# A change to a kernel

A Trainium2 kernel in raw Bass. Each change is traced through the code before it is run; then its result is given, and at the end why.

## The inputs

From the reference program:

~~~python
D_MODEL = 1024
BATCH = 1
SEQ = 512
DEPTH = 2
HEAD_DIM = 128
RET_HEADS = D_MODEL // (2 * HEAD_DIM)
RET_DK = HEAD_DIM
RET_DV = HEAD_DIM
HGRN_HEADS = D_MODEL // (2 * HEAD_DIM)
HGRN_DK = HEAD_DIM
HGRN_DV = HEAD_DIM
RET_WIDTH = RET_HEADS * RET_DV
HGRN_WIDTH = HGRN_HEADS * HGRN_DV
MIX_WIDTH = RET_WIDTH + HGRN_WIDTH
RET_QK_W = RET_HEADS * RET_DK
HGRN_QK_W = HGRN_HEADS * HGRN_DK
SPLIT_SIZES = (RET_QK_W, RET_QK_W, RET_WIDTH, RET_WIDTH,
               HGRN_QK_W, HGRN_QK_W, HGRN_WIDTH, HGRN_WIDTH)
IN_COLS = sum(SPLIT_SIZES)
D_FF = 2816
CONV_WIDTH = 3
CHUNK = 64
ROPE_BASE = 10000.0
EPS = 1e-6
N_MOD = 6
PLE_DIM = 256
HEAD_DIM_2 = 64
N_Q_HEADS = 16
N_KV_HEADS = 4
Q_PER_KV = N_Q_HEADS // N_KV_HEADS
WINDOW = 128
BLOCK = 128
ROPE_THETA = 10000.0
ATT_Q = N_Q_HEADS * HEAD_DIM_2
ATT_KV = N_KV_HEADS * HEAD_DIM_2
RW_HEADS = 16
RW_HEAD = 64
RW_DIM = RW_HEADS * RW_HEAD
DECAY_RANK = 64
ICLR_RANK = 64
GATE_RANK = 160
FFN_DIM = 2816
CONV_W = 3
def setup_inputs(seed=0):
    out = dict(first_inputs(seed))
    for name, value in second_inputs(seed + 1).items():
        if name != "x":
            out[name + "_2"] = value
    return out
def setup_inputs(seed=0):
    import zlib
    import numpy as np
    out = dict(_drawn_inputs(seed))
    spreads = {}
    factors = {'ret_norm_w': 6.259,
     'hgrn_norm_w': 5.295,
     'hgrn_lb_logits': 8.0,
     'norm2_w': 2.92,
     'conv_b': 8.0,
     'att_sinks_2': 4.739,
     'rw_gn_b_2': 4.947,
     'conv_b_2': 4.929}
    for name, (base, spread) in spreads.items():
        noise = np.random.default_rng([zlib.crc32(name.encode()), seed]).standard_normal(out[name].shape)
        drawn = base * np.exp(spread * noise) if base else spread * noise
        out[name] = __import__('jax').numpy.asarray(drawn.astype(out[name].dtype))
    for name, factor in factors.items():
        out[name] = (out[name] * factor).astype(out[name].dtype)
    return out
~~~

## The kernel

This version passes the check below. Parts that the changes do not touch are left out, as marked.

~~~python
from contextlib import ExitStack
import numpy as np
import concourse.bass as bass
from concourse import mybir
F32 = mybir.dt.float32
F32R = mybir.dt.float32r
I32 = mybir.dt.int32
ALU = mybir.AluOpType
ACT = mybir.ActivationFunctionType
AX = mybir.AxisListType
P = 128
D = 1024
S = 512
KD = D // P
DEPTH = 2
# ... lines 16 to 20 left out
class Steps:
    def __init__(self, eng, own):
        self.eng, self.own, self.count, self.last = eng, own, 0, None
    def do(self, ins, signal=None):
        if signal is None:
            self.count += 1
            signal = (self.own, self.count)
# ... lines 28 to 33 left out
class Stage:
    def __init__(self, run, ctx, tag):
        self.run, self.nc, self.ctx, self.tag, self.sems = run, run.nc, ctx, tag, []
        self.index = len(run.stages)
        run.stages.append(self)
# ... lines 39 to 43 left out
    def sem(self, name):
        s = self.nc.alloc_semaphore(name=f"{self.tag}_{name}")
        self.sems.append(s)
# ... lines 47 to 63 left out
class Ring:
# ... lines 65 to 71 left out
    def append(self, src, width, flush):
        size = 512 if width <= 512 else 1024
        self.at = -(-self.at // size) * size
        end = self.at + size - self.COLS
        before = sum(p[2] < end for p in self.pieces)
        self.pieces.append((src, width, self.at, before, flush))
        self.at += size
# ... lines 79 to 84 left out
        src, _, _, before, _ = self.pieces[n]
# ... lines 86 to 115 left out
def halved(units, count):
    out = [(i, src[:, 512 * h:512 * h + 512], 512, False) for h in range(2) for i, (src, _) in enumerate(units[:count])]
    out += [(i + count, src, width, i in (0, 2)) for i, (src, width) in enumerate(units[count:])]
# ... lines 119 to 121 left out
class Weights:
    def __init__(self, ring, stream):
        self.ring, self.hi, self.lo, self.base = ring, ring.hi, ring.lo, len(ring.pieces)
        self.widths, self.last = [], {}
        for i, (unit, src, width, flush) in enumerate(stream):
            ring.append(src, width, flush)
            self.widths.append(width)
            self.last[unit] = self.base + i + 1
        self.count = len(stream)
# ... lines 131 to 138 left out
    def first_pieces(self, st, count):
        self.ring.negate(st, self.base + count - 1)
    def released(self, st, used):
        own = self.ring.pieces[self.base:self.base + self.count]
        count = sum(before <= used for _, _, _, before, _ in own)
        if count:
            self.first_pieces(st, count)
# ... lines 146 to 150 left out
    def blocks(self, pe, out, hh, hl, k0=0, first=True, last=True, ready=None):
        s, ks = self.take(pe), self.widths[self.taken - 1] // P
        for k in range(ks):
            a = slice(s + k * P, s + (k + 1) * P)
            if ready is not None:
                ready(k0 + k)
            pe.matmul(out, self.hi[:, a], hh[:, k0 + k, :], start=first and k == 0, stop=False)
            pe.matmul(out, self.hi[:, a], hl[:, k0 + k, :], start=False, stop=False)
            mm = pe.matmul(out, self.lo[:, a], hh[:, k0 + k, :], start=False, stop=last and k == ks - 1)
            if k == ks - 1:
                mm.then_inc(self.ring.used, 1)
            yield k
    def project(self, pe, out, hh, hl, k0=0, first=True, last=True, between=None, ready=None):
        for k in self.blocks(pe, out, hh, hl, k0, first, last, ready):
            if between is not None:
                between(k)
    def project_tokens(self, pe, outs, hh, hl, u, cols, hi_ready=None, lo_ready=None, after=None):
        s = self.take(pe)
        nk = D // cols
        for j in range(nk):
# ... lines 171 to 179 left out
            for t, out in enumerate(outs):
                a = slice(t * P, (t + 1) * P)
                mm = pe.matmul(out, hl[:, k, a], self.hi[:, b], start=False, stop=k == KD - 1)
# ... lines 183 to 186 left out
    def project_group(self, pe, outs, hh, hl, edge):
        for h in range(2):
            at = [self.take(pe) for _ in outs]
            for j in range(4):
# ... lines 191 to 197 left out
                for s, out in zip(at, outs):
                    a = slice(s + j * P, s + (j + 1) * P)
                    mm = pe.matmul(out, self.hi[:, a], hl[:, k, :], start=False, stop=k == KD - 1)
                    if j == 3:
                        mm.then_inc(self.ring.used, 1)
class Edge:
# ... lines 204 to 261 left out
    def dve_norm(self, st, ahead=0):
        run = self.run
        for k in range(KD + 1):
            if ahead <= k < KD:
                self.dve_xn(st, k)
            if k:
                self.wait(st.eng, "h", k)
                st.do(st.eng.tensor_tensor(run.hl[:, k - 1, :], run.w[:, (k - 1) % 3, :],
# ... lines 270 to 295 left out
    def act_high(self, st, k, scale, after=0):
# ... lines 297 to 301 left out
    def dve_low(self, st, k, scale):
# ... lines 303 to 305 left out
        hh, x = run.hh[:, k, :].bitcast(F32), run.x[:, k, :]
        if scale is None:
            ins = st.eng.tensor_tensor(run.hl[:, k, :], x, hh, ALU.subtract)
        else:
            ins = st.eng.scalar_tensor_tensor(out=run.hl[:, k, :], in0=x, scalar=scale[:, k:k + 1], in1=hh,
                                              op0=ALU.mult, op1=ALU.subtract)
        st.do(ins, self.sig("lo", k + 1))
    def dve_again(self, st, scale):
        run = self.run
        for k in range(KD + 1):
# ... lines 316 to 319 left out
            if k:
                self.wait(st.eng, "hi", k)
                st.settle()
                st.do(st.eng.scalar_tensor_tensor(out=run.hl[:, k - 1, :], in0=run.w[:, (k - 1) % 3, :],
# ... lines 324 to 367 left out
RW = 1024
# ... lines 369 to 377 left out
A_AT, A_N = offsets(A_COLS)
# ... lines 379 to 381 left out
class RopeTables:
# ... lines 383 to 403 left out
    def dve_angles(self, st):
# ... lines 405 to 408 left out
        low = np.float32(two_pi - float(hi) - float(mid))
        for part in (hi, mid, low):
# ... lines 411 to 443 left out
        banks = run.banks
# ... lines 445 to 557 left out
def mixer_a(run, io, l, ws, edge, after, nxt):
    with ExitStack() as ctx:
        sc = Stage(run, ctx, f"ma{l}")
        x, banks, mods, par = run.x, run.banks, run.mods, run.par_a[:, l, :]
        hh, hl = run.hh, run.hl
# ... lines 563 to 593 left out
        p_free = sc.sem("p_free")
# ... lines 595 to 628 left out
        def _(act):
            st = Steps(act, own_a)
            def silu_parts(i, dst):
# ... lines 632 to 636 left out
                st.do(act.activation(sg[:, :], banks[i % 2][:, :], ACT.Tanh, scale=0.5), (p_free, i + 1))
# ... lines 638 to 714 left out
            for G in range(9):
                J = G - 1
                for u in range(3):
# ... lines 718 to 754 left out
                    elif G < 4:
# ... lines 756 to 758 left out
                        st.do(act.activation(raw[:, u, :], banks[i % 2][:, :], ACT.Copy), (p_free, i + 1))
# ... lines 760 to 762 left out
                    elif u == 0:
# ... lines 764 to 767 left out
                        st.do(act.activation(ez, banks[i % 2][:, :], ACT.Exp, scale=-1.0), (p_free, i + 1))
# ... lines 769 to 785 left out
        def _(pe):
# ... lines 787 to 792 left out
            for g in range(2):
                if g:
                    sc.enter(pe)
                for u in range(4):
                    ws.project_tokens(pe, [banks[b][:, :] for b in V_BANKS[g]], hh, hl, u, S,
# ... lines 798 to 881 left out
            for G in range(8):
                for u in range(3):
                    i = 3 * G + u
                    if i >= 2:
                        pe.wait_ge(p_free, i - 1)
# ... lines 887 to 889 left out
                    ws.project(pe, banks[i % 2][:, :], hh, hl, between=between)
# ... lines 891 to 895 left out
            early = [ws.blocks(pe, banks[b][:, :], mh, ml, k0=4 * half, first=half == 0, last=half == 1, ready=head_ready)
# ... lines 897 to 899 left out
            for n, unit in enumerate([0] * 4 + [1] * 4 + [2] * 4 + [3] * 2 + [4] * 2 + [5] * 2 + [3, 4, 5]):
                if n in last_jobs:
                    job(7, last_jobs[n])
                if n == 4:
                    pe.wait_ge(p_free, 24)
                next(early[unit])
# ... lines 906 to 908 left out
            for n in range(3, KD):
                after.wait(pe, "x", n - 2)
                ws.project(pe, banks[OUT_BANKS[n % 3]][:, :], mh, ml)
# ... lines 912 to 979 left out
        def forget(st, h, i):
            dve = st.eng
            dve.wait_ge(p_free, i + 1)
# ... lines 983 to 1046 left out
        def _(dve):
# ... lines 1048 to 1060 left out
            for G in range(9):
# ... lines 1062 to 1079 left out
                if G == 5:
                    dve.wait_ge(ada.used, ada.groups)
                    st.settle()
                    at, first, count = A_AT["ada_b"][0], 4 * groups[0], 4 * ada.groups
                    st.do(dve.tensor_tensor(mods[:, l, first:first + count], banks[7][:, 0:count],
                                            par[:, at + first:at + first + count], ALU.add), (mods_kept, 1))
# ... lines 1086 to 1138 left out
def ffn_a(run, io, l, ws, edge, after, nxt):
    with ExitStack() as ctx:
        sc = Stage(run, ctx, f"fa{l}")
        x, banks, mods, par = run.x, run.banks, run.mods, run.par_a[:, l, :]
        hh, hl = run.hh, run.hl
# ... lines 1144 to 1208 left out
        def _(pe):
            ws.project_group(pe, [banks[b][:, :] for b in (0, 2, 1, 3)], hh, hl, edge)
            sc.enter(pe)
            for j in range(2, KF):
                if j >= 3:
                    pe.wait_ge(a_made, j - 2)
                ws.project(pe, banks[A_BANKS[j % 3]][:, :], hh, hl)
                if j >= 3:
                    pe.wait_ge(v_free, j - 2)
                ws.project(pe, banks[V_BANKS[j % 3]][:, :], hh, hl)
# ... lines 1219 to 1223 left out
            for n in range(KD):
                if n >= 2:
                    after.wait(pe, "x", n - 1)
                for part in range(3):
                    ready = (lambda k: pe.wait_ge(lo_made, 2 * KD * (part // 2) + k + 1)) if n == 0 else None
                    ws.project(pe, banks[4 + n % 2][:, :], yh[part // 2], yl[part // 2], k0=KD * (part % 2),
# ... lines 1230 to 1295 left out
def down_units(w, l):
    out = []
    for n in range(KD):
        for k0 in range(0, KF, KD):
            k1 = min(k0 + KD, KF)
            out.append((w[l, n][:, k0 * P:k1 * P], (k1 - k0) * P))
    return out
PAIRS = 8
# ... lines 1304 to 1324 left out
def attention_b(run, io, l, ws, edge, again, nxt, mixed):
    with ExitStack() as ctx:
        sc = Stage(run, ctx, f"at{l}")
        half = run.eps[:, 3:4]
        banks, par = run.banks, run.par_b[:, l, :]
        hh, hl = run.hh, run.hl
# ... lines 1331 to 1343 left out
        p_free, v_used = sc.sem("p_free"), sc.sem("v_used")
# ... lines 1345 to 1356 left out
        def _(sp):
# ... lines 1358 to 1360 left out
            for nr in range(2 + KD):
                b = nr % 2
                sp.wait_ge(p_free, nr + 1)
# ... lines 1364 to 1368 left out
        def _(act):
# ... lines 1370 to 1402 left out
            for n in range(20):
# ... lines 1404 to 1410 left out
                if n < 12 and n not in (2, 3):
# ... lines 1412 to 1416 left out
                    st.do(act.activation(raw[:, b, :], bank_of(i)[:, :], ACT.Copy), (p_free, i + 1))
# ... lines 1418 to 1439 left out
        def _(pe):
# ... lines 1441 to 1483 left out
            for h in range(2):
                at = [ws.take(pe) for _ in range(3)]
                for j in range(4):
# ... lines 1487 to 1498 left out
                    for u in range(2):
                        a = slice(at[u] + j * P, at[u] + (j + 1) * P)
                        mm = pe.matmul(banks[u][:, :], ws.hi[:, a], hl[:, k, :], start=False, stop=k == KD - 1)
                        if j == 3:
                            mm.then_inc(ws.ring.used, 1)
                    for t in range(4):
                        a = slice(t * P, (t + 1) * P)
                        mm = pe.matmul(banks[2 + t][:, 0:256], hl[:, k, a], ws.hi[:, cols], start=False, stop=k == KD - 1)
# ... lines 1507 to 1510 left out
            for n in range(4, 20):
# ... lines 1512 to 1520 left out
                elif i >= 3:
                    pe.wait_ge(p_free, i - 2 if i < 5 else i - 1)
# ... lines 1523 to 1528 left out
                ws.project(pe, bank_of(i)[:, :], hh, hl, between=between)
            pe.wait_ge(ol_made, 8)
            pe.wait_ge(t_kept, 32)
            for m in range(8):
                if m >= 4:
                    pe.wait_ge(y_free, m - 3)
                ws.project(pe, banks[2 + m % 4][:, :], oh, ol)
# ... lines 1536 to 1628 left out
def rwkv_b(run, io, l, ws, again, nxt, y_all, y_hi, y_lo, gate):
    with ExitStack() as ctx:
        sc = Stage(run, ctx, f"rw{l}")
        half = run.eps[:, 3:4]
        banks, par = run.banks, run.par_b[:, l, :]
        hh, hl = run.hh, run.hl
# ... lines 1635 to 1643 left out
        wa, gd = sc.sb("wa", [P, S]), sc.sb("gd", [P, 2, S])
        lr, g2 = sc.sb("lr", [P, 2, P]), sc.sb("g2", [P, 2, 2, P])
        lm, im, cen = sc.sb("lm", [P, 3, C]), sc.sb("im", [P, 11, C], I32), sc.sb("cen", [P, P])
        ar, mk = ar + [sc.sb("ar1", [P, 2, S])], mk + [sc.sb("mk1", [P, NC, 2, C])]
        odd = [sc.sb(f"{n}1", [P, S]) for n in kinds[:-1]] + [run.rstd]
        mrb, xt, bt, ktt, vt = ([e[:, :], o[:, :]] for e, o in zip(even, odd))
        at_, rt = [t[:, 0, :] for t in ar], [t[:, 1, :] for t in ar]
        gg, bonus = sc.sb("gg", [P, 2, S]), sc.sb("bonus", [P, 2, S])
        halves = sc.sb("halves", [P, 20])
        ec = sc.sb("ec", [P, 2, NC])
        rhs, uu, state = sc.sb("rhs", [P, C]), sc.sb("uu", [P, C]), sc.sb("state", [P, C])
        bones = sc.sb("bones", [P, P])
        const_in, low_in, par_made = sc.sem("const_in"), [sc.sem("low_in0"), sc.sem("low_in1")], sc.sem("par_made")
        p_free, pd_free, pn_free = sc.sem("p_free"), sc.sem("pd_free"), sc.sem("pn_free")
        z_free, cen_made = sc.sem("z_free"), sc.sem("cen_made")
        wa_made, gd_made, lr_made, g_made = sc.sem("wa_made"), sc.sem("gd_made"), sc.sem("lr_made"), sc.sem("g_made")
        wsig, asig, b_made, c_made = sc.sem("wsig"), sc.sem("asig"), sc.sem("b_made"), sc.sem("c_made")
        enb_made, eb_made, ebm_made = sc.sem("enb_made"), sc.sem("eb_made"), sc.sem("ebm_made")
        sq_made, ssq_made, rn_made, rk_made = sc.sem("sq_made"), sc.sem("ssq_made"), sc.sem("rn_made"), sc.sem("rk_made")
        at_made, rt_made, bon_made = sc.sem("at_made"), sc.sem("rt_made"), sc.sem("bon_made")
        bbar_made, kbar_made = sc.sem("bbar_made"), sc.sem("kbar_made")
        f_made, f_free, tr_made = sc.sem("f_made"), sc.sem("f_free"), sc.sem("tr_made")
        k_made, b_free = sc.sem("k_made"), sc.sem("b_free")
        x_made, xt_made = sc.sem("x_made"), sc.sem("xt_made")
        ab_made, one_made = sc.sem("ab_made"), sc.sem("one_made")
        cx_made, cx_kept, xcx_made, xcxt_made = (sc.sem("cx_made"), sc.sem("cx_kept"), sc.sem("xcx_made"),
                                                 sc.sem("xcxt_made"))
        ch_made, ch_kept, y_kept = sc.sem("ch_made"), sc.sem("ch_kept"), sc.sem("y_kept")
        ysq_made, var_made, yr_made, y_done = (sc.sem("ysq_made"), sc.sem("var_made"), sc.sem("yr_made"),
                                               sc.sem("y_done"))
        g_free = sc.sem("g_free")
        own_a, own_v = sc.sem("own_a"), sc.sem("own_v")
        block = run.block
        LEVELS_ = len(INV_LEVELS)
# ... lines 1678 to 1684 stand in the diff
                      ("t2", p, 0, p_free), ("g", p, 1, p_free), ("bonus", p, 1, pd_free)]
        order += [("var", PAIRS - 2, 0, pn_free), ("var", PAIRS - 1, 1, pn_free)]
        place = {e[:2]: i for i, e in enumerate(order)}
        def read(name, p):
            i = place[name, p]
            who = order[i][3]
            return who, sum(e[3] is who for e in order[:i + 1])
        def bank(name, p):
            return banks[order[place[name, p]][2]]
        heads = (slice(0, C), slice(C, 2 * C))
        crossed = ((heads[0], heads[1]), (heads[1], heads[0]))
        def cut(c):
            return slice(c * C, (c + 1) * C)
        def chunks(ap):
            return ap.rearrange("p (c i) -> p c i", i=C)
        def each_chunk(mask):
            return mask.unsqueeze(1).broadcast_to([P, NC, C])
        def gate_bank(m):
            return banks[(2, 5, 3, 4)[m % 4]]
        def staged(f):
            q, i = (f - 3) // 3, (f - 3) % 3
            return f % 2 if f < 6 else (q + i // 2) % 2
        @block.sync
        def _(sp):
            sc.enter_and_clear(sp)
            sp.dma_start(lm[:, :, :], io["b_lm"]).then_inc(const_in, 16)
            sp.dma_start(im[:, :, :], io["b_im"]).then_inc(const_in, 16)
            sp.dma_start(bones[:, :], io["b_bones"]).then_inc(const_in, 16)
            sp.dma_start(reset, io["b_reset"]).then_inc(const_in, 16)
            for p in range(PAIRS):
                if p >= 2:
                    sp.wait_ge(g_made, p - 1)
                sp.dma_start(lr[:, p % 2, :], io["b_wlr"][l, p]).then_inc(low_in[p % 2], 16)
                sp.dma_start(g2[:, p % 2, :, :], io["b_wg2"][l, p]).then_inc(low_in[p % 2], 16)
            sc.leave(sp)
        @block.tensor
        def _(pe):
            def claim(name, p):
                i = place[name, p]
                for e in reversed(order[:i]):
                    if e[2] == order[i][2]:
                        pe.wait_ge(*read(*e[:2]))
                        break
                return bank(name, p)[:, :]
            def whole(name, p, lhs, rhs_, signal):
                pe.matmul(claim(name, p), lhs, rhs_, start=True, stop=True).then_inc(signal, 1)
# ... lines 1731 to 1738 left out
                        pe.wait_ge(xt_made, 6 * (p + 1))
                        pe.wait_ge(*read("t2", p))
                    for s_, o_ in crossed:
                        pe.matmul(banks[6][o_, 0:C], at_[b][s_, t], state[s_, :], start=True, stop=False)
                        mm = pe.matmul(banks[6][o_, 0:C], mk[b][s_, c, 0, :], vt[b][s_, t], start=False, stop=True)
                    mm.then_inc(ch_made, 1)
                    for s_ in heads:
                        pe.matmul(banks[7][s_, t], state[s_, :], rt[b][s_, t], start=True, stop=False)
                        pe.matmul(banks[7][s_, t], vt[b][s_, t], mk[b][s_, c, 1, :], start=False, stop=False)
                elif i % 3 == 1:
                    for s_, o_ in crossed:
                        mm = pe.matmul(banks[6][s_, C:2 * C], xt[b][o_, t], rhs[o_, :], start=True, stop=True)
                    mm.then_inc(ch_made, 1)
                else:
                    for s_ in heads:
                        mm = pe.matmul(banks[7][s_, t], uu[s_, :], mrb[b][s_, t], start=False, stop=True)
                    if c < NC - 1:
                        for s_ in heads:
                            pe.matmul(banks[6][s_, 2 * C:3 * C], bt[b][s_, t], uu[s_, :], start=True, stop=False)
                            mm = pe.matmul(banks[6][s_, 2 * C:3 * C], ktt[b][s_, t], vt[b][s_, t], start=False, stop=True)
                    mm.then_inc(ch_made, 1)
            def products(out, lhs, rhs_, signal):
                for c in range(NC):
                    for s_ in heads:
                        mm = pe.matmul(banks[out][s_, cut(c)], lhs[s_, cut(c)], rhs_[s_, cut(c)], start=True, stop=True)
                mm.then_inc(signal, 1)
            def decays(p):
                if p == 0:
                    pe.wait_ge(wa_made, 1)
                pe.wait_ge(low_in[p % 2], 32 * (p // 2 + 1))
                if p:
                    pe.wait_ge(f_free, 2 * p)
                    pe.wait_ge(x_made, 5 * p)
                whole("w", p, lr[0:64, p % 2, :], wa[0:64, :], lr_made)
# ... lines 1773 to 1789 stand in the diff
                if p == 0:
                    pe.wait_ge(gd_made, 2)
                out = claim("g", p)
                pe.matmul(out, g2[:, p % 2, 0, :], gd[:, 0, :], start=True, stop=False)
                pe.matmul(out, g2[:, p % 2, 1, :], gd[:, 1, :], start=False, stop=True).then_inc(g_made, 1)
            def scores(p):
                b = p % 2
                pe.wait_ge(rt_made, p + 1)
                pe.wait_ge(*read("w", p))
                if p:
                    pe.wait_ge(xt_made, 6 * p)
                if p >= 2:
                    pe.wait_ge(*read("var", p - 2))
                for c in range(NC):
                    for s_ in heads:
                        low = pe.matmul(banks[2][s_, cut(c)], a[s_, cut(c)], rt[b][s_, cut(c)], start=True, stop=True)
                    for s_, o_ in crossed:
                        up = pe.matmul(banks[4][o_, cut(c)], at_[b][s_, cut(c)], a[s_, cut(c)], start=True, stop=True)
                low.then_inc(f_made, 1)
                up.then_inc(f_made, 1)
            def scores_four(p, first, last):
                b = p % 2
                if first == 0:
                    pe.wait_ge(*read("a", p))
                    pe.wait_ge(*read("ssq", p))
                for c in range(first, last):
                    if c == 4:
                        pe.wait_ge(b_free, p + 1)
                    out = slice(c % 4 * P, (c % 4 + 1) * P)
                    for s_ in heads:
                        low = pe.matmul(banks[(5, 2)[c // 4]][s_, out], kt[s_, cut(c)], ar[b][s_, :, cut(c)], start=True,
                                        stop=True)
                    for s_, o_ in crossed:
                        up = pe.matmul(banks[3][o_, cut(c)], a[s_, cut(c)], at_[b][s_, cut(c)], start=True, stop=True)
                    if c % 4 == 3:
                        low.then_inc(k_made, 1)
                if last == NC:
                    up.then_inc(f_made, 1)
            def turned(p, j):
# ... lines 1829 to 1833 left out
                whole_bank = claim(f"t{j}", p)
# ... lines 1835 to 1843 left out
                pe.wait_ge(x_made, n + 1)
                if i:
                    pe.wait_ge(cx_kept, n)
                else:
                    pe.wait_ge(ab_made, p + 1)
                products(3, mabt, xx[p % 2], cx_made)
            def inverse(p, i):
                n = LEVELS_ * p + i
                pe.wait_ge(cx_kept, n + 1)
                pe.wait_ge(xt_made, 6 * p + i + 1)
                if i == 0:
                    pe.wait_ge(f_free, 2 * p + 1)
                products(5, xt[p % 2], pp, xcx_made)
            def inverse_t(p, i):
                pe.wait_ge(cx_kept, LEVELS_ * p + i + 1)
                pe.wait_ge(xt_made, 6 * p + i + 1)
                products(4, pp, xt[p % 2], xcxt_made)
            again.wait(pe, "lo", KD)
            for n in range(3):
                if n == 2:
                    sc.enter(pe)
                ws.project(pe, claim("low", n), hh, hl)
            for p in range(PAIRS):
                steps = iter(range(24))
                def chain_on():
                    if p:
                        chain(p - 1, next(steps))
                dense(p)
                chain_on()
                scores(p)
                chain_on()
                for first, last in ((0, 3), (3, 6), (6, 8)):
                    scores_four(p, first, last)
                    chain_on()
# ... lines 1878 to 1897 stand in the diff
                        inverse(p, i)
                    chain_on()
                    inverse_t(p, i)
                    chain_on()
                    if i == 2:
                        pe.wait_ge(rk_made, p + 1)
                        whole("bonus", p, bones[:, :], kp, bon_made)
                        chain_on()
            steps = iter(range(24))
            def last_chain(k):
                if k % 2:
                    chain(PAIRS - 1, next(steps))
            def last_var(k):
                if k == 5:
                    pe.wait_ge(ysq_made, PAIRS)
                    whole("var", PAIRS - 1, bones[:, :], yq[:, :], var_made)
            pe.wait_ge(f_free, 2 * PAIRS)
            pe.wait_ge(x_made, 5 * PAIRS)
            for m in range(KD):
                if m == 1:
                    pe.wait_ge(ysq_made, PAIRS - 1)
                    whole("var", PAIRS - 2, bones[:, :], yq[:, :], var_made)
                if m == 2:
                    pe.wait_ge(cx_kept, LEVELS_ * PAIRS)
                if m == 3:
                    pe.wait_ge(xt_made, 6 * PAIRS)
                if m >= 4:
                    pe.wait_ge(g_free, m - 3)
                ws.project(pe, gate_bank(m)[:, :], hh, hl,
                           between=last_chain if m < 6 else last_var if m == 6 else None)
            pe.wait_ge(*ws.done(first_gate + KD))
            pe.wait_ge(g_free, KD)
            pe.wait_ge(*read("var", PAIRS - 1))
            sc.leave(pe)
        @block.scalar
        def _(act):
# ... lines 1934 to 1937 left out
            def copy_out(name, p, f, n):
                act.wait_ge(*ws.done(n + 1))
                if 2 <= f < 6:
                    act.wait_ge(z_free, f - 1)
                elif f >= 6 and f % 3 < 2:
                    act.wait_ge(z_free, f)
                do(z[:, staged(f), 1:S + 1], bank(name, p)[:, :], ACT.Copy, signal=read(name, p))
# ... lines 1945 to 1954 left out
                do(yq[:, :], yq[:, :], ACT.Exp, scale=-0.5, signal=(yr_made, p + 1))
            sc.enter(act)
            act.wait_ge(par_made, 1)
            for n in range(3):
                ws.high(st, n + 1)
                copy_out("low", n, n, n)
            act.wait_ge(z_free, 1)
            do(wa[0:64, :], wa[0:64, :], ACT.Tanh, signal=(wa_made, 1))
            def decays(p):
                act.wait_ge(lr_made, 2 * p + 1)
                if p:
                    act.wait_ge(cx_made, 5 * p)
                st.settle()
                do(lw, bank("w", p)[:, :], ACT.Tanh, scale=0.5, bias=halves[:, p:p + 1], signal=read("w", p))
                do(lw, lw, ACT.Identity, scale=-0.5 * float(np.exp(-0.5)), bias=halves[:, 16:17], signal=(wsig, p + 1))
                act.wait_ge(lr_made, 2 * p + 2)
                if p:
                    act.wait_ge(f_made, 3 * p)
                    act.wait_ge(kbar_made, p)
                sigmoid_steps(st, a, bank("a", p)[:, :], (asig, p + 1), half, bias=halves[:, 8 + p:9 + p],
                              free=read("a", p))
            def first_exps(p):
                act.wait_ge(b_made, p + 1)
                if p:
                    act.wait_ge(tr_made, 3 * p)
                do(e1, cum, ACT.Exp, scale=-1.0, signal=(enb_made, p + 1))
                act.wait_ge(c_made, p + 1)
                do(lw, lw, ACT.Exp, signal=(ebm_made, p + 1))
            for p in range(PAIRS):
                n, f = 3 + 3 * p, 3 + 3 * p
                def square():
                    if p:
                        act.wait_ge(tr_made, 3 * p)
                    act.wait_ge(z_free, f + 1)
# ... lines 1989 to 1998 stand in the diff
                    copy_out("k", p, f, n)
                    decays(p)
                    for i in range(2):
                        act.wait_ge(z_free, 2 + i)
                        sigmoid_steps(st, gd[:, i, :], gd[:, i, :], (gd_made, i + 1), half)
                    first_exps(p)
                    square()
                    act.preload_act_table_set(LN_EXP)
                    copy_out("r", p, f + 1, n + 1)
                act.wait_ge(*read("ssq", p))
                do(kn, kn, ACT.Ln, scale=2.0 ** 20)
                do(kn, kn, ACT.Exp, scale=-0.5, bias=run.eps[:, 1:2], signal=(rn_made, p + 1))
                do(e0, cum, ACT.Exp, signal=(eb_made, p + 1))
                if p:
                    copy_out("r", p, f + 1, n + 1)
                if p >= 2:
                    log_var(p - 2)
                    rstd(p - 2)
                act.preload_act_table_set(TANH_EXP)
                ws.high(st, n + 2)
                copy_out("v", p, f + 2, n + 2)
                if p >= 2:
                    act.wait_ge(ch_made, 24 * (p - 1))
                else:
                    act.wait_ge(const_in, 64)
                do(chunks(xt[p % 2]), each_chunk(lm[:, 2, :]), ACT.Copy, signal=(one_made, 2 * p + 1))
                act.wait_ge(z_free, f + 2)
                do(chunks(xx[p % 2]), each_chunk(lm[:, 2, :]), ACT.Copy, signal=(one_made, 2 * p + 2))
                ws.high(st, n + 3)
                act.wait_ge(f_made, 3 * p + 3)
                do(mabt, banks[3][:, :], ACT.Copy, signal=(ab_made, p + 1))
                def keep_turned(j):
                    dst = (vt, bt, ktt)[j][p % 2]
                    act.wait_ge(tr_made, 3 * p + j + 1)
                    for i in range(4):
                        q, h = i // 2, i % 2
                        src = bank(f"t{j}", p)[q * C:(q + 1) * C, :].rearrange("p (c h k) -> p c h k", c=4, h=2)
                        out = dst[h * C:(h + 1) * C, :].rearrange("p (c two k) -> p c two k", c=4, two=2)
                        do(out[:, :, q, :], src[:, :, h, :], ACT.Copy, signal=read(f"t{j}", p) if i == 3 else None)
                keep_turned(0)
                for i in range(LEVELS_):
                    q = LEVELS_ * p + i
                    act.wait_ge(cx_made, q + 1)
                    if q:
                        act.wait_ge(xcxt_made, q)
                    do(pp, banks[3][:, :], ACT.Copy, signal=(cx_kept, q + 1))
                    if i < 2:
                        keep_turned(i + 1)
                    if i == 2:
                        act.wait_ge(g_made, p + 1)
                        if p >= 2:
# ... lines 2050 to 2057 stand in the diff
            keep_y(PAIRS - 2)
            act.wait_ge(cx_made, LEVELS_ * PAIRS)
            act.wait_ge(xcxt_made, LEVELS_ * PAIRS)
            for m in range(KD):
                ws.high(st, first_gate + m + 1)
                if m >= 6:
                    nxt.first_pieces(st, m - 5)
                if m == 5:
                    keep_y(PAIRS - 1)
                if m == 6:
                    open_gate(5)
                if m != 5:
                    open_gate(m)
                if m == 1:
                    act.preload_act_table_set(LN_EXP)
                    log_var(PAIRS - 2)
                    rstd(PAIRS - 2)
                if m == 6:
                    act.preload_act_table_set(LN_EXP)
                    log_var(PAIRS - 1)
                    rstd(PAIRS - 1)
            st.settle()
            sc.leave(act)
        @block.vector
        def _(dve):
            st = Steps(dve, own_v)
            def do(ins, signal=None):
                st.do(ins, signal)
                st.settle()
            def chain(p, i):
                n = 24 * p + i
                dve.wait_ge(ch_made, n + 1)
                done = (ch_kept, n + 2)
                if i % 3 == 0:
# ... lines 2092 to 2124 left out
            def split_y(p):
                y = y_all[:, p, :]
                do(dve.tensor_copy(y_hi[:, p, :], y))
                do(dve.tensor_tensor(y_lo[:, p, :], y, y_hi[:, p, :].bitcast(F32), ALU.subtract),
                   (run.y_made, PAIRS * l + p + 1))
            sc.enter(dve)
            do(dve.memset(z[:, :, 0:1], 0.0))
            do(dve.memset(halves[:, 16:17], -0.5 * float(np.exp(-0.5))))
            do(dve.tensor_scalar(halves[:, 0:8], par[:, B_AT["w0"][0]:B_AT["w0"][1]], 0.5, None, ALU.mult))
            do(dve.tensor_scalar(halves[:, 8:16], par[:, B_AT["a0"][0]:B_AT["a0"][1]], 0.5, None, ALU.mult),
               (par_made, 1))
            do(dve.memset(state[:, :], 0.0), (ch_kept, 1))
            shift(0, "low", 0, wa[:, :], col("mu_wa", 0))
            shift(1, "low", 1, gd[:, 0, :], col("mu_g", 0))
            shift(2, "low", 2, gd[:, 1, :], col("mu_g", 1))
            dve.wait_ge(const_in, 64)
            do(dve.scalar_tensor_tensor(out=cen[:, :], in0=bones[:, :], scalar=-1.0 / C, in1=run.eye[:, :],
                                        op0=ALU.mult, op1=ALU.add), (cen_made, 1))
            for p in range(PAIRS):
                f, b = 3 + 3 * p, p % 2
                def step(*which):
                    if p:
                        for i in which:
                            chain(p - 1, i)
                def decays():
                    dve.wait_ge(wsig, p + 1)
                    do(dve.tensor_tensor_scan(cum, reset, lw, 0.0, ALU.mult, ALU.add), (b_made, p + 1))
                    do(dve.tensor_tensor(lw, cum, lw, ALU.subtract), (c_made, p + 1))
                    dve.wait_ge(asig, p + 1)
                    do(dve.tensor_scalar(kp, a, 1.0, col("k_a", p), ALU.subtract, ALU.mult))
                def keys(q):
                    if q:
                        dve.wait_ge(tr_made, 3 * q)
                    shift(3 + 3 * q, "k", q, ks, col("mu_k", q))
# ... lines 2159 to 2164 stand in the diff
                dve.wait_ge(ssq_made, p + 1)
                do(dve.tensor_scalar(kn, bank("ssq", p)[:, :], 1e-24, None, ALU.max), read("ssq", p))
                dve.wait_ge(rn_made, p + 1)
                do(dve.scalar_tensor_tensor(out=kn, in0=ks, scalar=col("k_k", p), in1=kn, op0=ALU.mult, op1=ALU.mult))
                do(dve.tensor_tensor(a, kn, a, ALU.mult))
                do(dve.tensor_tensor(a, a, e1, ALU.mult))
                dve.wait_ge(ebm_made, p + 1)
                do(dve.scalar_tensor_tensor(out=at_[b], in0=kn, scalar=-1.0, in1=lw, op0=ALU.mult, op1=ALU.mult),
                   (at_made, p + 1))
                shift(f + 1, "r", p, r, col("mu_r", p))
                dve.wait_ge(eb_made, p + 1)
                do(dve.tensor_tensor(rt[b], r, e0, ALU.mult), (rt_made, p + 1))
                do(dve.scalar_tensor_tensor(out=kp, in0=r, scalar=col("r_k", p), in1=kp, op0=ALU.mult, op1=ALU.mult),
                   (rk_made, p + 1))
                step(0)
                def keep_low(q):
                    dve.wait_ge(k_made, 2 * p + q + 1)
                    both = lm[:, 0:2, :].rearrange("p m k -> p (m k)").unsqueeze(1).broadcast_to([P, 4, P])
                    dst = mk[b][:, 4 * q:4 * q + 4, :, :].rearrange("p c m k -> p c (m k)")
                    src = banks[(5, 2)[q]][:, :].rearrange("p (c k) -> p c k", c=4)
                    do(dve.tensor_tensor(dst, src, both, ALU.mult), (f_free, 2 * p + q + 1))
                def keep_mrb():
                    dve.wait_ge(f_made, 3 * p + 2)
                    do(dve.tensor_tensor(chunks(mrb[b]), chunks(banks[2][:, :]), each_chunk(lm[:, 1, :]), ALU.mult),
                       (b_free, p + 1))
                def put(dst, m, src, signal):
                    do(dve.copy_predicated(chunks(dst), each_chunk(im[:, m, :]), chunks(src)), signal)
                def first_x():
                    dve.wait_ge(f_made, 3 * p + 2)
                    dve.wait_ge(one_made, 2 * p + 2)
                    put(xx[b], 0, banks[4][:, :], (x_made, LEVELS_ * p + 1))
                def first_xt():
                    dve.wait_ge(ab_made, p + 1)
                    put(xt[b], 5, mabt, (xt_made, 6 * p + 1))
# ... lines 2199 to 2216 left out
                ends = ec[:, b, :].unsqueeze(2).broadcast_to([P, NC, C])
                do(dve.tensor_tensor(chunks(e0), chunks(a), ends, ALU.mult), (bbar_made, p + 1))
                step(6)
                first_xt()
                step(7)
                do(dve.tensor_tensor(chunks(e1), chunks(kt), ends, ALU.mult), (kbar_made, p + 1))
                step(8)
                add_x(0)
                step(9)
                add_xt(0)
                step(10)
                if p >= 2:
                    normed(p - 2)
                step(11)
                if p >= 2:
                    with_bonus(p - 2)
                step(12)
                add_x(1)
                step(13)
                add_xt(1)
                if p >= 2:
                    gated(p - 2)
                step(14)
                keep_low(1)
                step(15)
                add_x(2)
                step(16)
                add_xt(2)
                step(17)
                dve.wait_ge(bon_made, p + 1)
                do(dve.tensor_tensor(bonus[:, b, :], bank("bonus", p)[:, :], v, ALU.mult), read("bonus", p))
                step(18)
                step(19)
                add_x(3)
# ... lines 2251 to 2258 stand in the diff
            dve.wait_ge(tr_made, 3 * PAIRS)
            for i in range(24):
                chain(PAIRS - 1, i)
                if i >= 2 and i - 2 < PAIRS - 2:
                    split_y(i - 2)
                if i == 10:
                    post(PAIRS - 2)
                    split_y(PAIRS - 2)
            post(PAIRS - 1)
            split_y(PAIRS - 1)
            st.settle()
            sc.leave(dve)
def units_mx(io, l):
    return whole_units([(io["b_wor"][l, n], D) for n in range(KD)] + [(io["b_wout"][l, n], D) for n in range(KD)])
def mix_b(run, io, l, ws, edge, nxt, mixed, gate, yh, yl, mh):
    with ExitStack() as ctx:
        sc = Stage(run, ctx, f"mx{l}")
        banks, par = run.banks, run.par_b[:, l, :]
        sc.sb("y_split", [P, 2 * KD, S])
        ml = sc.sb("m_lo", [P, KD, S], F32R)
        y_free, ml_made, z_made = sc.sem("y_free"), sc.sem("ml_made"), sc.sem("z_made")
        own_a, own_v = sc.sem("own_a"), sc.sem("own_v")
        block = run.block
        gain = par[:, B_AT["norm_mix_post"][0]:B_AT["norm_mix_post"][1]]
        scale = par[:, B_AT["norm_ffn_pre"][0]:B_AT["norm_ffn_pre"][1]]
        @block.sync
        def _(sp):
            sc.enter_and_clear(sp)
            sc.leave(sp)
        @block.scalar
        def _(act):
            st = Steps(act, own_a)
            sc.enter(act)
            for m in range(KD):
# ... lines 2293 to 2318 left out
        def _(pe):
            for m in range(KD):
# ... lines 2321 to 2325 left out
                ws.project(pe, banks[6 + m % 2][:, :], yh, yl, ready=ready)
            for m in range(KD):
# ... lines 2328 to 2330 left out
                ws.project(pe, banks[m % 2][:, :], mh, ml, ready=ready)
# ... lines 2332 to 2366 left out
def ffn_b(run, io, l, ws, edge, after, nxt):
    with ExitStack() as ctx:
        sc = Stage(run, ctx, f"fb{l}")
        banks, par = run.banks, run.par_b[:, l, :]
        hh, hl = run.hh, run.hl
# ... lines 2372 to 2408 left out
        def _(pe):
# ... lines 2410 to 2412 left out
            ws.project_group(pe, [banks[n][:, :] for n in range(4)], hh, hl, edge)
            ws.project(pe, banks[4][:, :], hh, hl, between=second_sum)
            ws.project(pe, banks[5][:, :], hh, hl)
            sc.enter(pe)
            for n in range(6, 2 * KF):
                pe.wait_ge(a_free, n - 5)
                ws.project(pe, banks[n % 6][:, :], hh, hl)
            for m in range(KD):
# ... lines 2421 to 2424 left out
                for part, k0 in enumerate(range(0, KF, KD)):
                    ready = (lambda k: pe.wait_ge(lo_made, k + 1)) if m == 0 else None
                    ws.project(pe, banks[4 + m % 2][:, :], yh, yl, k0=k0, first=part == 0, last=part == 2, ready=ready)
# ... lines 2428 to 2474 left out
def ple_b(run, io, l, ws, edge, after, nxt):
    with ExitStack() as ctx:
        sc = Stage(run, ctx, f"pl{l}")
        x, banks, par = run.x, run.banks, run.par_b[:, l, :]
        hh, hl = run.hh, run.hl
# ... lines 2480 to 2549 left out
        def _(pe):
# ... lines 2551 to 2569 left out
            ws.project(pe, banks[4][:, :], hh, hl, ready=edge.lo_ready(pe))
            sc.enter(pe)
            for m in range(1, KD):
                if m >= 2:
                    pe.wait_ge(g_free, m - 1)
                ws.project(pe, banks[4 + m % 2][:, :], hh, hl)
# ... lines 2576 to 2645 left out
class Run:
    CONSTS = 16 * (1 + 2 * DEPTH)
    def __init__(self, nc, ctx, block):
# ... lines 2649 to 2654 left out
        self.banks = [ctx.enter_context(nc.psum_tensor(f"bank{i}", [P, 512], F32)) for i in range(8)]
# ... lines 2656 to 2662 left out
        self.hh, self.hl = sb("h_hi", [P, KD, S], F32R), sb("h_lo", [P, KD, S], F32R)
# ... lines 2664 to 2688 left out
        ws, edges = {}, {}
# ... lines 2690 to 2745 left out
def arrays_a(inp):
    w_in = inp["w_in"]
    wv = np.stack([token_units(w_in[:, :, 1024:1536], S), token_units(w_in[:, :, 3072:3584], S)], 1)
    order = []
    for names in ((0, 512, 1536), (2560, 2048, 3584)):
        for h in range(HEADS):
            order += [o // P + h for o in names]
    wh = tiles(w_in)[:, order].reshape(DEPTH, 2, 12, P, D)
# ... lines 2754 to 2807 left out
def arrays_b(inp):
# ... lines 2809 to 2816 left out
    low = np.concatenate([rw[:, :, 3 * RW:], np.zeros((DEPTH, D, 96), np.float32)], -1)
# ... lines 2818 to 2820 left out
    order = heads_order = np.array(heads)
# ... lines 2822 to 2837 left out
    out = {
# ... lines 2839 to 2842 left out
        "b_wlow": tiles(low), "b_wrkv": np.stack(rkv, 2).reshape(DEPTH, 3 * PAIRS, P, D),
# ... lines 2844 to 2854 left out
~~~

## The check

Each version is built for the chip and then run in the instruction-level simulator with its race detector on. The run must end, and the outputs must be finite and agree with the reference within bounds. A version can fail by a data race, a semaphore race, a deadlock, NaN or inf, wrong values, a read of memory that it has not written, or a refusal by the build. The simulator fills memory that was never written with NaN and refuses most reads of bytes that still belong to an earlier tile. The race detector takes semaphore waits and drains, with what follows from them, as order. Queue order serves between TensorE's matmuls and transposes, except in the row-tile case below; on another engine it does not order a compute instruction's write after an earlier compute instruction's read, whatever the distance. It also counts as data races, when nothing orders them, two engines on one PSUM bank and 32-partition quadrant, reads included; two matmuls from different row tiles of one tiling mode into one bank and quadrant; and two Pool instructions in which different Q7 cores both read or both write the same 16 partitions, the cores being counted from each operand's start partition. A wait on an engine's compute instruction covers its earlier compute instructions. Most reads of SBUF or PSUM bytes last written under another tensor's name are refused, padding included.

## Change 1, to the kernel above

~~~diff
--- before.py
+++ after.py
@@ -1678,7 +1678,9 @@
         first_gate = 3 + 3 * PAIRS
         order = [("low", 0, 0, p_free), ("low", 1, 1, p_free), ("low", 2, 0, p_free)]
         for p in range(PAIRS):
-            order += [("k", p, 0, p_free), ("w", p, 2, p_free), ("a", p, 5, p_free), ("ssq", p, 3, pd_free)]
+            low = [("w", p, 2, p_free), ("a", p, 5, p_free)]
+            order += low + [("k", p, 0, p_free)] if p else [("k", p, 0, p_free)] + low
+            order.append(("ssq", p, 3, pd_free))
             if p >= 2:
                 order.append(("var", p - 2, 4, pn_free))
             order += [("r", p, 1, p_free), ("v", p, 0, p_free), ("t0", p, 0, p_free), ("t1", p, 0, p_free),
@@ -1773,17 +1775,17 @@
                 whole("a", p, lr[64:128, p % 2, :], wa[64:128, :], lr_made)
             def dense(p):
                 def sums(k):
-                    if k == (4 if p else 5):
+                    if k == 5:
                         pe.wait_ge(sq_made, p + 1)
                         if p:
                             pe.wait_ge(cx_kept, 5 * p)
                         whole("ssq", p, bones[:, :], e0, ssq_made)
-                    if k == 6 and p >= 2:
+                    if k == 1 and p >= 2:
                         pe.wait_ge(ysq_made, p - 1)
                         pe.wait_ge(xt_made, 6 * p)
                         whole("var", p - 2, bones[:, :], yq[:, :], var_made)
+                ws.project(pe, claim("k", p), hh, hl)
                 if p == 0:
-                    ws.project(pe, claim("k", p), hh, hl)
                     decays(p)
                 ws.project(pe, claim("r", p), hh, hl, between=sums)
                 ws.project(pe, claim("v", p), hh, hl)
@@ -1878,20 +1880,12 @@
                 turned(p, 0)
                 chain_on()
                 more = p + 1 < PAIRS
-                ahead = ws.blocks(pe, banks[0][:, :], hh, hl) if more else None
-                def key_blocks(count):
-                    for _ in range(count if more else 0):
-                        next(ahead)
                 for i in range(LEVELS_):
                     lower(p, i)
                     chain_on()
                     if i < 2:
                         turned(p, i + 1)
                         chain_on()
-                    if i == 2 and more:
-                        claim("k", p + 1)
-                    if i in (2, 3):
-                        key_blocks(KD // 2)
                     if i == LEVELS_ - 1 and more:
                         decays(p + 1)
                     if i < LEVELS_ - 1:
@@ -1989,10 +1983,11 @@
                     do(e0, ks, ACT.Square, scale=col("k_k", p), signal=(sq_made, p + 1))
                 if p:
                     decays(p)
-                    square()
                     if p >= 2:
                         keep_y(p - 2)
                     first_exps(p)
+                    copy_out("k", p, f, n)
+                    square()
                     act.preload_act_table_set(LN_EXP)
                 else:
                     ws.high(st, n + 1)
@@ -2050,8 +2045,6 @@
                             act.wait_ge(y_done, p - 1)
                         do(gg[:, p % 2, :], bank("g", p)[:, :], ACT.Copy, signal=read("g", p))
                         ws.high(st, n + 4)
-                    if i == 3 and p + 1 < PAIRS:
-                        copy_out("k", p + 1, f + 3, n + 3)
             def open_gate(m):
                 act.wait_ge(*ws.done(first_gate + m + 1))
                 sigmoid_steps(st, gate[:, m, :], gate_bank(m)[:, :], None, half, free=(g_free, m + 1))
@@ -2159,6 +2152,8 @@
                 if p == 0:
                     keys(0)
                 decays()
+                if p:
+                    keys(p)
                 do(dve.scalar_tensor_tensor(out=kp, in0=kp, scalar=1.0, in1=ks, op0=ALU.add, op1=ALU.mult))
                 dve.wait_ge(enb_made, p + 1)
                 do(dve.tensor_tensor(kt, kp, e1, ALU.mult))
@@ -2251,8 +2246,6 @@
                 step(20)
                 add_xt(3)
                 step(21)
-                if p + 1 < PAIRS:
-                    keys(p + 1)
                 step(22)
                 add_xt(4)
                 step(23)
~~~

### Trace

1. The hunks in order.
 - `order`: for p ≥ 1 the entries become w, a, k, ssq. For p = 0 they stay k, w, a, ssq. This alters every `read()` count on `p_free` and every `claim`.
 - `dense`/`sums`: ssq (bank 3) is issued at block 5 of r for every p. var (bank 4) moves from block 6 to block 1. The k projection (bank 0) is issued here for every p.
 - TensorE level loop: `ahead`, `key_blocks` and the early `claim("k", p + 1)` go.
 - ScalarE pair head: for p ≥ 1 the order is decays, keep_y, first_exps, copy_out k, square.
 - ScalarE level loop: `copy_out("k", p + 1, f + 3, n + 3)` at i == 3 goes.
 - VectorE: `keys(p)` comes after `decays()`, and `keys(p + 1)` after step 21 goes.

2. `order += low + [k] if p else [k] + low` parses as a conditional over both sums. `low` is a list here. In `scores` and `scores_four`, `low` is assigned inside the function, so it is a separate local there. Nothing printed reads the outer name.

3. Do the `p_free` counts match the increments? All come from ScalarE.
 - For p = 0 the issue order is low 0, 1, 2, k, w, a, r, v, t0, t1, t2, g: counts 1 to 12, as in the list.
 - For p = 1 `decays(1)` signals w = 13 and a = 14, `copy_out("k", ...)` gives 15, then r 16, v 17, t0 18, t1 19, t2 20, g 21. The list gives the same.
 - For p = 7 the pattern repeats: w, a, k from 67, ending with g at 75.
 - ssq and bonus count on `pd_free` from VectorE, var on `pn_free`, so moving var before ssq on TensorE changes no count. These match.

4. Bank 0. `claim("k", 1)` searches backwards for bank 0 and finds `t2` of pair 0, count 11, signalled by the last copy of `keep_turned(2)`. That copy is issued at i = 1 of pair 0. The next bank 0 user is v, whose claim waits for k, count 15. So no projection starts over an unread result. Banks 2 and 5 find the previous w and a, as they did.

5. Bank 3 for ssq: for p ≥ 1 `pe.wait_ge(cx_kept, 5 * p)` stands, so ScalarE has read the last product. VectorE reads ssq, and `scores_four` waits on `read("ssq", p)` before writing the bank. Bank 4 for var: `pe.wait_ge(xt_made, 6 * p)` covers VectorE's last read by `add_xt(4)`, and `scores` waits on `read("var", p - 2)`. The two removed triggers carried no other waits.

6. Can pair p start, say p = 1? TensorE issues `decays(1)` at the last level of pair 0, then k, then r. ScalarE runs `decays(1)`, then `first_exps(1)`, which waits on `b_made` 2 and `c_made` 2. VectorE makes both in `decays()`, before it enters `keys(1)`. ScalarE then copies k, VectorE shifts it, and ScalarE squares after `z_free` 7. TensorE meets `sq_made` 2 at block 5 of r; k is complete by then. No edge points back to r.

7. For p = 2 var is met at block 1 of r, before ssq. It waits on `ysq_made` 1 and `xt_made` 12. `keep_y(0)` now precedes `first_exps(2)`, the copy of k and the square, so nothing ahead of it on ScalarE waits for r. Its body is left out; in the code before the change it preceded `first_exps` too, and its only visible source is the finished chain of pair 0. VectorE's `add_xt(4)` of pair 1 precedes its `decays()` of pair 2. No cycle appears.

8. Does the untouched `ws.high(st, n + 4)` at i == 2 now wait for k of the next pair, which TensorE issues only after level 4? That would hang, since levels 3 and 4 need `cx_kept` from ScalarE. The body of `high` is left out, but the last pair settles it. At p = 7, n + 4 = 28 = `first_gate` + 1, the count after gate projection 0. In the passing code that projection already comes after pair 7's level loop, with `more` false. Had the call waited for that use, the kernel before the change would hang at pair 7. The pieces of k, r, v have the same 1024 columns as one another (tile width D), and the gate's piece covers the same KD blocks in one `take`, so the call for p = 0 to 6 stands in the same position. It does not need the use of piece n + 3.

9. The z slots. For k, f = 6 at p = 1: `staged(6)` gives q = 1, slot 1. The previous writer of slot 1 is v of pair 0 (f = 5, `f % 2` = 1). `copy_out` takes the `f >= 6 and f % 3 < 2` arm and waits `z_free` 6, after v's shift. r at f = 7 takes slot 1 and waits `z_free` 7, after k's shift. v at f = 8 takes slot 0, as before the change. At p = 7, f = 24 uses slot 1 after v of pair 6 (f = 23, slot 1), `z_free` 24. The slots close.

10. `ks`: written by `keys(p)` after `tr_made` 3p, read by `kp`, by the square and by `kn`. The last pair's square finished before VectorE passed `ssq_made` p. The new write is later than the old one and its last read is unchanged, so a buffer sharing these bytes gains no overlap from it. `decays()` uses `a`, `lw`, `cum`, `kp` and reads no `ks`; the next line `kp = (kp + 1) * ks` follows `keys(p)`. Pair 0 keeps `keys(0)` first.

11. `e0` is written by the square after `tr_made` 3p, so the prior pair's turned operand has been read. `e1` has the same wait in `first_exps`. Moving first_exps before the square touches `e1`, `lw` and `cum` only, against `e0` and `ks`. TensorE reads `e0` for ssq before ScalarE's later `Exp` into it, which follows `read("ssq", p)`.

12. The chain count is unchanged: 1 + 1 + 3 + 1 before the levels, then 4 + 4 + 4 + 3 + 3 = 18, total 24. The `chain_on` calls around the deleted blocks remain. Weight pieces are still taken as k, r, v per pair.

13. The riskiest point is the ring call at i == 2 with k moved behind it; pair 7, where the same call precedes gate projection 0, closes it. The riskiest new access is k into bank 0, closed by the claim on `t2`. Counts, slots and operand lifetimes agree, and no wait was lost. The forecast is a pass; the unseen bodies of `keep_y` and `high` leave a small chance of deadlock.

Verdict before the run: it passes the check (chance of passing: 91 in 100).

### Result

The version passed the check. It also gave the right result on a Trainium2 chip.

## Why change 1 passed

A near version deadlocked:

~~~text
DeadlockException: Deadlock detected!
simulate(): machine quiescent with 8 timeline(s) still parked — deadlock:
  Core 0: ACT waits for an instruction of its own.
  Core 0: ACT is stuck at I-19452 (Activation, kernel.py:1929): rw0_p_free (Sem177) is 13 and must be >= 14. ACT I-19457 (Activation, kernel.py:1310) would add 1, but comes 3 instructions after this wait, on the same engine; 61 more instructions would add to it.
  Core 0: DVE is stuck at I-20500 (TensorScalarPtr, kernel.py:2142): rw0_wsig (Sem186) is 1 and must be >= 2. ACT I-19452 (Activation, kernel.py:1929) would add 1, but ACT is stuck at it; 6 more instructions would add to it.
[cut]
~~~

From that version to this one:

~~~diff
--- before.py
+++ after.py
@@ -1679,5 +1679,7 @@
         order = [("low", 0, 0, p_free), ("low", 1, 1, p_free), ("low", 2, 0, p_free)]
         for p in range(PAIRS):
-            order += [("k", p, 0, p_free), ("w", p, 2, p_free), ("a", p, 5, p_free), ("ssq", p, 3, pd_free)]
+            low = [("w", p, 2, p_free), ("a", p, 5, p_free)]
+            order += low + [("k", p, 0, p_free)] if p else [("k", p, 0, p_free)] + low
+            order.append(("ssq", p, 3, pd_free))
             if p >= 2:
                 order.append(("var", p - 2, 4, pn_free))
~~~

The place most likely to break is the numbering of `p_free`. `read()` does not read the semaphore: it counts entries of `order`, so that list must follow the order in which ScalarE really signals. For p ≥ 1 ScalarE now runs `decays(p)` before `copy_out("k", p, f, n)`. The line `order += low + [("k", p, 0, p_free)] if p else [("k", p, 0, p_free)] + low` makes the list agree. Pair 0 ends at 12, so pair 1 has w = 13, a = 14, k = 15. Pair 0 keeps k first, as its own branch does.

The near version left k first for every pair. There `read("w", 1)` gave 14, while the Tanh in `decays(1)` was really the thirteenth increment. I-19452 adds to `wsig`, so it is the Identity step after that Tanh; it waits for `p_free` 14 with the semaphore at 13. The next increment, I-19457, comes 3 instructions later on the same queue. VectorE's wait for `wsig` 2 follows. The total agrees: 13 + 1 + 61 = 75, the list's last `p_free` count.

The rule comes from the code and the message: a numbered signal must equal its true place among the increments.

The trace in hindsight. The forecast was right. Step 3 decided it: recounted, pair 0 gives 4 to 12 after the three low entries, pair 1 gives w 13, a 14, k 15 up to g 21, and pair 7 runs from 67 to 75. One sentence of step 1 is false: the new `order` does not alter "every `read()` count on `p_free` and every `claim`". Only the counts of w, a and k for p ≥ 1 change (13, 14, 15 for pair 1; r stays 16), and every `claim` still finds the same earlier entry; the forecast did not rest on that sentence. Step 13 ranked the ring call above this numbering, but step 3 had already closed the numbering. Steps 7 and 8 rested on the left-out bodies of `keep_y` and `high`; the run settles that neither call deadlocks here.

To carry over. When a change reorders signalling instructions on one engine and semaphore counts are derived from a separate list, recount that list against the engine's new issue order, for the first trip and for a later one. A swap of two entries alone can make the engine wait for its own later increment.
